# A change to a kernel

A Trainium2 kernel in raw Bass. Each change is traced through the code before it is run; then its result is given, and at the end why.

## The inputs

From the reference program:

~~~python
D_MODEL = 2048
BATCH = 1
SEQ = 256
DEPTH = 2
N_MIXERS = 2
HGRN_EXPAND = 128
HGRN_HEADS = D_MODEL // HGRN_EXPAND
HGRN_F_DIM = HGRN_HEADS * HGRN_EXPAND
HGRN_I_DIM = D_MODEL
HGRN_HEAD_I = HGRN_I_DIM // HGRN_HEADS
CHUNK = 64
CONV_WIDTH = 3
D_FF = 5632
EPS = 1e-6
N_HGRN = (DEPTH + 1) // 2
N_SC = DEPTH // 2
kernel_name = "hgrn2_shortconv_interleaved_trunk"
_drawn_inputs = setup_inputs
def setup_inputs(seed: int = 0) -> dict:
    key = jax.random.key(seed)
    ks = jax.random.split(key, 16)
    f32 = jnp.float32
    def w(k, shape, fan_in):
        return jax.random.normal(k, shape, f32) * (fan_in ** -0.5)
    def gain(k, shape):
        return 1.0 + 0.02 * jax.random.normal(k, shape, f32)
    return {
        "x": jax.random.normal(ks[0], (BATCH, SEQ, D_MODEL), f32),
        "norm_mix": gain(ks[1], (DEPTH, D_MODEL)),
        "norm_ffn": gain(ks[2], (DEPTH, D_MODEL)),
        "hgrn_w_in": w(ks[3], (N_HGRN, D_MODEL, 2 * HGRN_F_DIM + 2 * HGRN_I_DIM), D_MODEL),
        "hgrn_lb_table": 0.1 * jax.random.normal(ks[4], (DEPTH + 1, HGRN_F_DIM), f32),
        "hgrn_out_norm": gain(ks[5], (N_HGRN, HGRN_I_DIM)),
        "hgrn_w_out": w(ks[6], (N_HGRN, HGRN_I_DIM, D_MODEL), HGRN_I_DIM),
        "sc_w_in": w(ks[7], (N_SC, D_MODEL, 3 * D_MODEL), D_MODEL),
        "sc_conv": w(ks[8], (N_SC, CONV_WIDTH, D_MODEL), CONV_WIDTH),
        "sc_w_out": w(ks[9], (N_SC, D_MODEL, D_MODEL), D_MODEL),
        "ffn_w_up": w(ks[10], (DEPTH, D_MODEL, 2 * D_FF), D_MODEL),
        "ffn_conv": w(ks[11], (DEPTH, CONV_WIDTH, 2 * D_FF), CONV_WIDTH),
        "ffn_w_down": w(ks[12], (DEPTH, D_FF, D_MODEL), D_FF),
        "final_norm": gain(ks[13], (D_MODEL,)),
    }
def setup_inputs(seed=0):
    import zlib
    import numpy as np
    out = dict(_drawn_inputs(seed))
    spreads = {}
    factors = {'hgrn_lb_table': 7.612, 'hgrn_out_norm': 3.49, 'final_norm': 7.726, 'norm_ffn': 5.137}
    for name, (base, spread) in spreads.items():
        noise = np.random.default_rng([zlib.crc32(name.encode()), seed]).standard_normal(out[name].shape)
        drawn = base * np.exp(spread * noise) if base else spread * noise
        out[name] = __import__('jax').numpy.asarray(drawn.astype(out[name].dtype))
    for name, factor in factors.items():
        out[name] = (out[name] * factor).astype(out[name].dtype)
    return out
~~~

## The kernel

This version passes the check below. Parts that the changes do not touch are left out, as marked.

~~~python
from contextlib import ExitStack
import concourse.bass as bass
from concourse import mybir
F32 = mybir.dt.float32
F32R = mybir.dt.float32r
U8 = mybir.dt.uint8
ALU = mybir.AluOpType
ACT = mybir.ActivationFunctionType
P = 128
D = 2048
T = 256
FF = 5632
TAPS = 3
EPS = 1e-6
DT = D // P
FT = FF // P
HEADS = 16
TG = 4
GC = TG * P
KC = 2
KW = 4
TW = 2
GW = TW * P
RING = 4
STAGES = 2
SETS = 2
# ... lines 27 to 30 left out
NORM_MIX, NORM_FFN, LB, OUT_NORM = 0, 2 * DT, 4 * DT, 7 * DT
SC_CONV = 8 * DT
FFN_CONV = SC_CONV + TAPS * DT
FFN_ROWS = 2 * TAPS * 2 * FT
PARS = FFN_CONV + FFN_ROWS
class Phase:
    def __init__(self, before, n, groups, k_tiles, scales=0, corrects=True, parts=2):
        self.n, self.groups, self.cpg, self.parts = n, groups, k_tiles // KC, parts
        self.cpi, self.api = groups * self.cpg, groups * parts
# ... lines 40 to 44 left out
        assert self.cpi % RING == 0 and self.c0 % RING == 0 and self.api % SETS == 0
    def steps(self, first, g):
        if self.parts == 1:
            order = [(0, k) for k in range(self.cpg)]
        elif first and g == 0 and self is HGRN_OUT:
            order = [(0, 0), (0, 1), (1, 0), (1, 1), (0, 2), (1, 2), (0, 3), (1, 3)]
        elif first and g == 0 and self.cpg == 8:
            order = [(0, 0), (0, 1), (1, 0), (0, 2), (1, 1), (0, 3), (1, 2), (1, 3)]
        else:
            order = [(part, k) for part in range(2) for k in range(self.cpg // 2)]
        last = self.cpg // self.parts - 1
        return [(part, k, k == 0, k == last) for part, k in order]
    def runs(self, first, g, end):
        single = self.parts == 1 or self is HGRN_IN and first and g == 0
        paired = 0 if single else self.cpg - RUN if self is HGRN_OUT and first and g == 0 else end
        return [range(k, k + RUN) for k in range(0, paired, RUN)] + [range(k, k + 1) for k in range(paired, end)]
HGRN_IN = Phase(None, 4, 4, DT, scales=3)
HGRN_OUT = Phase(HGRN_IN, 2, 2, DT)
UP0 = Phase(HGRN_OUT, 11, 2, DT, scales=2)
DOWN0 = Phase(UP0, 2, 2, FT, corrects=False, parts=1)
SC_IN = Phase(DOWN0, 2, 6, DT, scales=6)
SC_OUT = Phase(SC_IN, 2, 2, DT, corrects=False)
UP1 = Phase(SC_OUT, 11, 2, DT, scales=2)
DOWN1 = Phase(UP1, 2, 2, FT, corrects=False, parts=1)
CHUNKS = DOWN1.c0 + DOWN1.n * DOWN1.cpi
# ... lines 70 to 77 left out
WARM = 16
S_HGRN = S_RS_HGRN + 1
LEVEL, OUTPUT = range(2)
PLAN = [(2, LEVEL, -1), (3, LEVEL, 0), (5, LEVEL, 1), (6, LEVEL, 2), (8, LEVEL, 3), (10, LEVEL, 4),
        (12, LEVEL, 5), (13, LEVEL, 6), (15, LEVEL, 7), (17, OUTPUT, 0)]
V_GROUP = 2
LEAD = 2
HGRN_STAGES = len(PLAN)
RS_AT = 6
LATE_RS_AT = 8
S_RS_OUT = S_HGRN + HGRN_STAGES * HGRN_IN.n
S_RS_UP0 = S_RS_OUT + 1
# ... lines 90 to 96 stand in the diff
    if end > 2:
        with e.Fori(1, end) as i:
            body(i, False)
    elif end == 2:
        body(1, False)
    if peel_last:
        body(phase.n - 1, False)
def trunk(nc, x, parameters, hgrn_w_in, hgrn_w_out, sc_w_in, sc_w_out, ffn_w_up, ffn_w_down, final_norm, identity,
          level_masks, out):
    with ExitStack() as ctx:
        def sb(name, shape, dt=F32):
            return ctx.enter_context(nc.sbuf_tensor(name, shape, dt))
        def sem(name):
            return ctx.enter_context(nc.semaphore(name))
        with nc.sbuf_tensor("act", [P, FT, 2, T], F32R) as act:
            pass
        act_low = sb("act_low", [P, DT, 2, T], F32R)
        scratch_at = ExitStack()
        def scratch(name, shape, dt=F32):
            return scratch_at.enter_context(nc.sbuf_tensor(name, shape, dt))
# ... lines 117 to 125 left out
        x_mirror = scratch("x_mirror", [P, DT, 2, P], F32R)
        sq_mirror = scratch("sq_mirror", [P, 2, P])
        scratch_at.close()
        act_high = sb("act_high", [P, FT - DT, 2, T], F32R)
        h = sb("h", [P, DT, T])
        h_tok = scratch("h_tok", [P, T // P, D])
        final_w = scratch("final_w", [P, D])
        scratch_at.close()
        xn = sb("xn", [P, DT, 2, T], F32R)
# ... lines 135 to 138 left out
        ta = sb("ta", [P, TG, T])
        tb = sb("tb", [P, TG, T])
        sq_acc = sb("sq_acc", [P, 2, T])
        std = sb("std", [P, T + 2])
        rs = sb("rs", [P, T + 2])
        sq_tok = sb("sq_tok", [P, DT // TG, T // P])
# ... lines 145 to 153 left out
        acc = ctx.enter_context(nc.psum_tensor("acc", [P, SETS, TW, 2 * T], F32))
        side = ctx.enter_context(nc.psum_tensor("side", [P, STAGES, TG * T], F32))
# ... lines 156 to 160 left out
        x_loaded = [sem(f"x_loaded{n}") for n in range(DT // TG)]
        par_loaded = sem("par_loaded")
        conv_par_loaded = sem("conv_par_loaded")
        ident_loaded, masks_loaded = sem("ident_loaded"), sem("masks_loaded")
# ... lines 165 to 171 left out
        stage_done = sem("stage_done")
        stage_free = sem("stage_free")
# ... lines 174 to 180 left out
        h_ready = sem("h_ready")
        sq_ready = sem("sq_ready")
        sq_sum = sem("sq_sum")
        input_hi_ready = sem("input_hi_ready")
        xhi_ready = sem("xhi_ready")
        xn_ready = sem("xn_ready")
        mirror_ready = sem("mirror_ready")
        act_ready = sem("act_ready")
        var_ready = sem("var_ready")
        std_ready = sem("std_ready")
        gate_sig = sem("gate_sig")
        conv_ready = sem("conv_ready")
        silu_ready = sem("silu_ready")
# ... lines 194 to 199 stand in the diff
        y_ready = sem("y_ready")
        y_scale = sem("y_scale")
        y_tok_ready = sem("y_tok_ready")
        y_last_ready = sem("y_last_ready")
# ... lines 204 to 209 stand in the diff
            return tokens[..., ::-1]
        def at(i, per, first):
            return i * per + first
        def rows_of(phase, w, k, part, col):
            if phase.parts == 1:
                return w[k * KC * P:(k + 1) * KC * P, bass.ds(col, GC)].rearrange("(k p) n -> p k n", p=P)
            return w[k * KW * P:(k + 1) * KW * P, bass.ds(col + part * GW, GW)].rearrange("(k p) n -> p k n", p=P)
        def raw_slot(phase, c):
            if phase.parts == 1:
                return raw[:, c % RING].rearrange("p a n -> p (a n)").rearrange("p (k n) -> p k n", k=KC)
# ... lines 220 to 225 stand in the diff
                        for kk, (part, k, _, _) in enumerate(phase.steps(first, g)):
                            c = phase.c0 + g * phase.cpg + kk
                            if first and phase is HGRN_IN and g == 0 and kk in X_LOADED_BEFORE:
                                load_x(X_LOADED_BEFORE[kk])
                            if first and phase is HGRN_IN and (g, kk) == (0, LATE_PARAMETERS_BEFORE):
# ... lines 231 to 236 stand in the diff
                            sp.dma_start(raw_slot(phase, c), rows_of(phase, w, k, part, column(i, g))) \
                                .then_inc(w_loaded[c % RING], 16)
                loop(sp, phase, body)
            def load_x(g):
                sp.dma_start(h[:, g * TG:(g + 1) * TG, :], x[:, g * TG:(g + 1) * TG, :]).then_inc(x_loaded[g], 16)
            def load_late_parameters():
                sp.dma_start(par[:, SC_CONV:], parameters[:, SC_CONV:]).then_inc(conv_par_loaded, 16)
                sp.dma_start(masks[:], level_masks).then_inc(masks_loaded, 16)
                sp.dma_start(ident[:], identity).then_inc(ident_loaded, 16)
            def load_first(rows):
                sp.dma_start(raw[:, 0, 0:KW // 2], rows[:, 0:KW // 2]).then_inc(first_rows_loaded, 16)
                sp.dma_start(raw[:, 0, KW // 2:], rows[:, KW // 2:]).then_inc(w_loaded[0], 16)
            sp.dma_start(h[:, 0:TW, :], x[:, 0:TW, :]).then_inc(first_x_loaded, 16)
            stream(HGRN_IN, hgrn_w_in[0], lambda i, g: i * GC + [D, 0, 2 * D, 3 * D][g])
            stream(HGRN_OUT, hgrn_w_out[0], lambda i, g: i * (2 * GC) + g * GC)
            stream(UP0, ffn_w_up[0], lambda i, g: i * GC + g * FF)
            stream(DOWN0, ffn_w_down[0], lambda i, g: i * (2 * GC) + g * GC)
            stream(SC_IN, sc_w_in[0], lambda i, g: i * (2 * GC) + (g // 3) * GC + [D, 2 * D, 0][g % 3])
            stream(SC_OUT, sc_w_out[0], lambda i, g: i * (2 * GC) + g * GC)
            stream(UP1, ffn_w_up[1], lambda i, g: i * GC + g * FF)
            stream(DOWN1, ffn_w_down[1], lambda i, g: i * (2 * GC) + g * GC)
            y = out[0].rearrange("(b p) n -> p b n", p=P)
            for b in range(T // P):
                sp.wait_ge(y_tok_ready, b + 1)
                sp.dma_start(y[:, b, 2 * GC:3 * GC], y_tok[:, b, 2 * GC:3 * GC]).then_inc(y_stored, 16)
                sp.wait_ge(y_last_ready, b + 1)
                sp.dma_start(y[:, b, 3 * GC:], y_tok[:, b, 3 * GC:]).then_inc(y_stored, 16)
            sp.wait_ge(y_stored, 16 * 4 * (T // P))
        @block.gpsimd
        def _(pool):
            for t in (ones, sq_acc, pad):
                nc.gpsimd.memset(t[:], 1.0 if t is ones else 0.0).then_inc(inits, 1)
            nc.gpsimd.memset(a_diag[:], 0.0).then_inc(inits, 1)
        @block.scalar
        def _(act_e):
# ... lines 272 to 277 left out
            def correction(i, phase, g, part, c):
                done = hi_used if phase is HGRN_IN and g == V_GROUP else lo_used
                act_e.wait_ge(done, at(i, phase.cpi, c + 1 + RING))
                a = g * phase.parts + part
                act_e.wait_ge(acc_free, at(i, phase.api, phase.a0 + a + SETS))
                if phase is HGRN_IN and g == V_GROUP:
                    for b in range(T // P):
                        o = nc.scalar.activation(corr[:, b, :], acc[:, a % SETS, b, T:], ACT.Copy,
                                                 scale=rs[:, T + b:T + b + 1])
                else:
                    o = nc.scalar.activation(corr[:], acc[:, a % SETS, :, T:], ACT.Copy)
                o.then_inc(corr_ready, 1)
            def phase_of(phase, pieces, peel_last=False):
                def body(i, first):
                    for g in range(phase.groups):
                        for kk, (part, _, _, ends) in enumerate(phase.steps(first, g)):
                            c = phase.c0 + g * phase.cpg + kk
                            last = isinstance(i, int) and i * phase.cpi + c + RING >= CHUNKS
                            if not last:
                                split(i, phase, c + RING)
                            if ends and phase.corrections:
                                correction(i, phase, g, part, c)
                            pieces(i, first, g, kk)
                loop(act_e, phase, body, peel_last)
# ... lines 302 to 313 left out
            def residual(i, r, part, tile, weight):
                act_e.wait_ge(h_ready, at(i, 4, r + part + 1))
                high_parts(tile + part * TW, weight, TW).then_inc(xhi_ready, 1)
                nc.scalar.activation(ta[:, part * TW:(part + 1) * TW, :], h[:, bass.ds(tile + part * TW, TW), :],
                                     ACT.Square).then_inc(sq_ready, 1)
            def residual_phase(phase, r0, weight, rs_n=None, carry=None):
                def pieces(i, first, g, kk):
                    if carry and first:
                        carry(g, kk)
                    if rs_n is not None and first and (g, kk) == (0, RS_AT):
# ... lines 324 to 326 left out
                    if rs_n is not None and kk == phase.cpg - 1:
                        for part in range(phase.parts):
                            residual(i, r0 + g * phase.parts, part, tile, weight)
                    elif rs_n is None and ends:
                        residual(i, r0 + g * phase.parts, part, tile, weight)
                phase_of(phase, pieces)
            def up_phase(phase, n, rs_n):
                def pieces(i, first, g, kk):
                    if first and (g, kk) == (0, RS_AT):
                        root(rs_n)
                    if (g, kk) == (1, 2):
                        act_e.wait_ge(conv_ready, at(i, 1, n + 1))
                        nc.scalar.activation(ta[:], ta[:], ACT.Silu).then_inc(silu_ready, 1)
                phase_of(phase, pieces)
# ... lines 341 to 359 left out
            def output_steps(i, g, kk):
                if (g, kk) == (0, 0):
                    act_e.wait_ge(scaled_ready, at(i, HGRN_IN.scales, 3))
                    nc.scalar.activation(tb[:], ta[:], ACT.Sigmoid).then_inc(gate_sig, 1)
                if (g, kk) == (0, 3):
                    s = S_HGRN + HGRN_STAGES - 1
                    act_e.wait_ge(act_ready, at(i, 1, 1))
                    nc.scalar.activation(qh[:], side[:, s % STAGES].rearrange("p (j t) -> p j t", j=TG), ACT.Square) \
                        .then_inc(sq_ready, 1)
            def hgrn(i, first, g, kk):
                if first and (g, kk) == (0, X_LATE_AT):
                    input_high_parts(X_LATE)
                if first and g == 0 and kk in SQUARES_AT:
                    n = SQUARES_AT.index(kk)
                    if n >= 2:
                        act_e.wait_ge(sq_sum, n - 1)
                    nc.scalar.activation([ta, tb][n % 2][:], h[:, n * TG:(n + 1) * TG, :], ACT.Square) \
                        .then_inc(sq_ready, 1)
                if first and (g, kk) == (0, HGRN_IN.cpg - 1):
# ... lines 379 to 384 left out
                if (g, kk) in ((1, 0), (2, 0)):
                    act_e.wait_ge(scaled_ready, at(i, HGRN_IN.scales, g))
                    nc.scalar.activation(tb[:], ta[:], ACT.Sigmoid).then_inc(gate_sig, 1)
                if not first:
                    output_steps(i - 1, g, kk)
            phase_of(HGRN_IN, hgrn)
            residual_phase(HGRN_OUT, 0, NORM_FFN, rs_n=1, carry=lambda g, kk: output_steps(HGRN_IN.n - 1, g, kk))
            up_phase(UP0, 0, 2)
            def turned_residual(n):
                for part in range(TG // TW):
                    residual(0, 8 + n * (TG // TW), part, n * TG, NORM_MIX + DT)
            def down(i, first, g, kk):
# ... lines 397 to 399 left out
                if kk != DOWN0.cpg - 1:
                    return
                act_e.wait_ge(lo_used, DOWN0.c0 + (n + 1) * DOWN0.cpg + RING)
                if n:
                    act_e.wait_ge(stage_done, S_DOWN + n)
                for b in range(T // P):
                    o = nc.scalar.activation(sums[:, b], acc[:, (DOWN0.a0 + n) % SETS, b, :], ACT.Copy)
                o.then_inc(acc_free, 1)
            phase_of(DOWN0, down)
            def sc(i, first, g, kk):
                if first and (g, kk) == (0, 0):
                    turned_residual(DT // TG - 1)
                if first and (g, kk) == (0, RS_AT):
                    root(3)
            phase_of(SC_IN, sc)
            residual_phase(SC_OUT, 16, NORM_FFN + DT)
            up_phase(UP1, UP0.n, 4)
            def final(i, first, g, kk):
                if first and (g, kk) == (0, 0):
                    act_e.wait_ge(lo_used, DOWN1.c0 + RING)
                    act_e.dma_start(final_w[:], final_norm.partition_broadcast(P)).then_inc(final_w_loaded, 16)
                    nc.scalar.activation(std[:, 0:1], ones[:, 0:1], ACT.Sqrt)
                if kk == DOWN1.cpg - 1:
                    n = i * DOWN1.groups + g
                    for b in range(T // P):
                        squares(n, b)
                        if n == DT // TG - 1:
                            finish(b)
# ... lines 428 to 434 stand in the diff
                nc.scalar.activation(std[:, b:b + 1], std[:, b:b + 1], ACT.Sqrt).then_inc(std_ready, 1)
                act_e.wait_ge(y_ready, 2 * (T // P))
                act_e.wait_ge(y_scale, b + 1)
                for n in range(2):
                    y = y_tok[:, b, n * GC:(n + 1) * GC]
                    nc.scalar.activation(y, y, ACT.Copy, scale=rs[:, b:b + 1]).then_inc(y_scaled, 1)
                for n in range(2):
                    act_e.wait_ge(y_scaled, 2 * b + n + 1)
                    act_e.dma_start(out[0].rearrange("(b p) n -> p b n", p=P)[:, b, n * GC:(n + 1) * GC],
                                    y_tok[:, b, n * GC:(n + 1) * GC]).then_inc(y_stored, 16)
            phase_of(DOWN1, final, peel_last=True)
        @block.vector
        def _(dve):
# ... lines 448 to 458 left out
            def phase_of(phase, pieces, peel_last=False, ahead=None, into=None):
                def body(i, first):
                    links[2] = 0
                    for g in range(phase.groups):
                        for kk, (part, _, _, ends) in enumerate(phase.steps(first, g)):
                            c = phase.c0 + g * phase.cpg + kk
                            last = isinstance(i, int) and i * phase.cpi + c + RING >= CHUNKS
                            if ahead:
                                ahead(i, first, g, kk)
                            early = first and phase is HGRN_IN and g == 0
                            if early and ends:
                                corrected(i, phase, g, part, into(g))
                            if not last:
                                split(i, phase, c + RING)
                            if ends and phase.corrections and not early:
                                corrected(i, phase, g, part, into(g))
                            pieces(i, first, g, kk)
                    if first:
                        links[1] = links[2]
                    assert links[1] == links[2]
                links[1] = 0
                loop(dve, phase, body, peel_last)
                links[0] += phase.n * links[1]
                links[1] = links[2] = 0
# ... lines 483 to 492 left out
            def rms(n, stage, width=T):
                dve.wait_ge(stage_done, stage + 1)
                v.memset(sq_acc[:], 0.0)
                v.tensor_scalar(std[:, 0:width], side[:, stage % STAGES, 0:width], 1.0 / D, EPS, ALU.mult, ALU.add) \
                    .then_inc(var_ready, 1)
                dve.wait_ge(var_ready, n + 1)
                v.sem_inc(stage_free, 1)
                dve.wait_ge(std_ready, n + 1)
                then(v.reciprocal(rs[:, 0:width], std[:, 0:width]))
            def corrected(i, phase, g, part, dst):
                a = g * phase.parts + part
                dve.wait_ge(corr_ready, at(i, phase.corrections, phase.corr0 + a + 1))
                if phase is HGRN_IN and g == V_GROUP:
                    for b in range(T // P):
                        o = v.scalar_tensor_tensor(
                            out=vt[:, part * TW:(part + 1) * TW, b, :],
                            in0=acc[:, a % SETS, b, 0:T].rearrange("p (c d) -> p c d", d=P), scalar=rs[:, T + b:T + b + 1],
                            in1=corr[:, b, :].rearrange("p (c d) -> p c d", d=P), op0=ALU.mult, op1=ALU.add)
                else:
                    o = v.tensor_tensor(dst[:, part * TW:(part + 1) * TW, :], acc[:, a % SETS, :, 0:T],
                                        corr[:], ALU.add)
                o.then_inc(acc_free, 1)
            def await_corrected(i, phase, g):
                dve.wait_ge(acc_free, at(i, phase.api, phase.a0 + (g + 1) * phase.parts + SETS))
            def scaled(i, phase, g, n, dst):
                await_corrected(i, phase, g)
                v.tensor_tensor(dst, dst, rs[:, None, 0:T].to_broadcast([P, TG, T]), ALU.mult) \
# ... lines 520 to 522 left out
            def add_squares(i, per, n, sums, src):
                dve.wait_ge(sq_ready, at(i, per, n + 1))
                dve.wait_ge(sq_sum, at(i, per, sums))
                v.tensor_tensor(sq_acc[:], sq_acc[:], src, ALU.add).then_inc(sq_sum, 1)
            def low_parts(tile, weight, n=TG):
                for j in range(n):
                    o = v.scalar_tensor_tensor(out=xn[:, bass.ds(tile + j, 1), 1, :], in0=h[:, bass.ds(tile + j, 1), :],
                                               scalar=par[:, bass.ds(weight + tile + j, 1)],
                                               in1=xn[:, bass.ds(tile + j, 1), 0, :].bitcast(F32),
                                               op0=ALU.mult, op1=ALU.subtract)
                o.then_inc(xn_ready, 1)
            def split_act(i, tile, src):
                dst = act[:, bass.ds(tile, TG), :, :]
                link(v.tensor_copy(dst[:, :, 0, :], src), i)
                v.tensor_tensor(dst[:, :, 1, :], src, dst[:, :, 0, :].bitcast(F32), ALU.subtract).then_inc(act_ready, 1)
            late = [0, 0]
            carried = []
            def convolve(link, dst, column, step, tiles=range(TG)):
                for tap in reversed(range(TAPS)):
                    for j in tiles:
                        w = par[:, bass.ds(column + tap * step + j, 1)]
                        src = pad[:, j, tap:tap + T]
                        if tap == TAPS - 1:
                            o = v.tensor_scalar(dst[:, j, :], src, w, None, ALU.mult)
                        else:
                            o = v.scalar_tensor_tensor(out=dst[:, j, :], in0=src, scalar=w, in1=dst[:, j, :],
# ... lines 549 to 556 left out
            def residual_phase(phase, r0, sq0, weight, rs_n=None, rs_stage=None, ahead=None):
                carry = carried.pop() if carried else None
                def pieces(i, first, g, kk):
# ... lines 560 to 566 left out
                    if rs_n is not None and kk == phase.cpg - 1:
                        await_corrected(i, phase, g)
                        link(v.tensor_tensor(tb[:], tb[:], rs[:, None, 0:T].to_broadcast([P, TG, T]), ALU.mult), i)
                        for part in range(phase.parts):
                            dst = h[:, bass.ds(tile + part * TW, TW), :]
                            v.tensor_tensor(dst, dst, tb[:, part * TW:(part + 1) * TW, :], ALU.add).then_inc(h_ready, 1)
                        for part in range(phase.parts):
                            dve.wait_ge(h_ready, at(i, 4, r + part + 1))
                            normed(i, phase, r, sq, part, tile, weight)
                    elif rs_n is None and ends:
# ... lines 577 to 581 left out
                        v.tensor_tensor(dst, dst, acc[:, a % SETS, :, T:], ALU.add).then_inc(h_ready, 1)
                        dve.wait_ge(h_ready, at(i, 4, r + part + 1))
                        v.sem_inc(acc_free, 1)
                        normed(i, phase, r, sq, part, tile, weight)
                phase_of(phase, pieces, ahead=ahead, into=lambda g: tb)
            def up_phase(phase, n, rs_n, rs_stage, conv):
                late_links = 7
                late_base = late[0]
                def late_steps(i, g, kk):
# ... lines 591 to 607 left out
                    else:
                        dst = act[:, bass.ds(i * TG, TG), :, :]
                        v.tensor_tensor(dst[:, :, 1, :], tb[:], dst[:, :, 0, :].bitcast(F32), ALU.subtract) \
                            .then_inc(act_ready, 1)
                        assert late[1] == late_links
                def pieces(i, first, g, kk):
# ... lines 614 to 622 left out
                    if (g, kk) == (1, 1):
                        convolve(lambda ins: link(ins, i), ta, conv + i * TG, 2 * FT, (2, 3)).then_inc(conv_ready, 1)
# ... lines 625 to 640 left out
            v.sem_inc(lo_ready, RING)
            v.sem_inc(acc_free, SETS)
            v.sem_inc(stage_free, STAGES)
# ... lines 644 to 661 left out
            def level_operands(i, m):
# ... lines 663 to 668 left out
                if n == P:
                    v.tensor_tensor(kl[:, buf], kh[:, :, 0:P], suf[:, :, 0:P], ALU.mult).then_inc(qk_ready, 1)
# ... lines 671 to 692 left out
            def take_stage(i, stage):
                s = S_HGRN + stage
                _, _, m = PLAN[stage]
                src = side[:, s % STAGES]
# ... lines 697 to 710 left out
                o.then_inc(stage_free, 1)
# ... lines 712 to 716 left out
            def output_steps(i, g, kk):
                if g:
                    return
                if kk == 0:
                    late[1] = 0
                    dve.wait_ge(stage_done, at(i, HGRN_STAGES, S_HGRN + HGRN_STAGES - 1))
                    v.sem_inc(stage_seen, 1)
# ... lines 724 to 727 left out
                if kk == 2:
                    s = S_HGRN + HGRN_STAGES - 1
                    o_t = side[:, s % STAGES].rearrange("p (j t) -> p j t", j=TG)
                    dve.wait_ge(stage_done, at(i, HGRN_STAGES, s + 1))
# ... lines 732 to 738 left out
                    v.tensor_tensor(dst[:, :, 1, :], tb[:], dst[:, :, 0, :].bitcast(F32), ALU.subtract) \
                        .then_inc(act_ready, 1)
            def output_sums(i, g, kk):
# ... lines 742 to 744 left out
                v.sem_inc(stage_free, 1)
                late_link(i, v.tensor_tensor(sq_acc[:], sq_acc[:], qh[:, 0:2, :], ALU.add))
                v.tensor_tensor(sq_acc[:], sq_acc[:], qh[:, 2:4, :], ALU.add).then_inc(sq_sum, 1)
                assert late[1] == late_links
            def last_take(i, g, kk):
                for stage, (after, what, _) in enumerate(PLAN):
                    if what == LEVEL and g * HGRN_IN.cpg + kk - 2 * HGRN_IN.cpg == after + 2:
                        dve.wait_ge(stage_free, at(i, HGRN_STAGES, S_HGRN + stage + 1 + STAGES))
            def hgrn(i, first, g, kk):
                n = g * HGRN_IN.cpg + kk - 2 * HGRN_IN.cpg
                if first and (g, kk) == (0, X_LATE_AT):
                    input_low_parts(X_LATE)
                if first and g == 0 and kk in SQUARES_AT:
                    n_sq = SQUARES_AT.index(kk)
                    dve.wait_ge(sq_ready, n_sq + 1)
                    src = [ta, tb][n_sq % 2]
                    then(v.tensor_tensor(sq_acc[:], sq_acc[:], src[:, 0:2, :], ALU.add))
                    then(v.tensor_tensor(sq_acc[:], sq_acc[:], src[:, 2:4, :], ALU.add))
                    if n_sq == DT // TG - 1:
                        then(v.tensor_copy(sq_mirror[:], mirrored(sq_acc[:, :, P:])))
                    v.sem_inc(sq_sum, 1)
                if first and (g, kk) == (0, last):
                    rms(0, S_RS_HGRN, T + 2)
                if kk == last and g != V_GROUP:
                    scaled(i, HGRN_IN, g, min(g, V_GROUP), ta[:])
# ... lines 770 to 773 left out
                if (g, kk) == (1, 0):
                    dve.wait_ge(gate_sig, at(i, 3, 1))
                    for j in range(TG):
                        c = bass.ds(i * TG + j, 1)
                        o = v.tensor_scalar(fpre[:, j, :], tb[:, j, :], one_less_lb[:, c], lb[:, c], ALU.mult, ALU.add)
                    link(o, i)
                    v.tensor_scalar(kh[:], fpre[:], -1.0, 1.0, ALU.mult, ALU.add)
                    v.tensor_scalar(kl[:, 1], mirrored(fpre[:, :, P:]), -1.0, 1.0, ALU.mult, ALU.add)
                if not first:
                    output_sums(i - 1, g, kk)
                if n == 0:
                    dve.wait_ge(gate_sig, at(i, 3, 2))
                    v.scalar_tensor_tensor(out=qh[:], in0=ta[:], scalar=float(P) ** -0.5, in1=tb[:],
                                           op0=ALU.mult, op1=ALU.mult).then_inc(qk_ready, 1)
                    dve.wait_ge(qk_ready, at(i, 1 + len(LEVELS), 1))
            def levels(i, first, g, kk):
# ... lines 790 to 792 left out
                n = g * HGRN_IN.cpg + kk - 2 * HGRN_IN.cpg
                done = [stage for stage, (after, what, _) in enumerate(PLAN) if what == LEVEL and n == after + 1]
                for stage in done:
                    dve.wait_ge(stage_done, at(i, HGRN_STAGES, S_HGRN + stage + 1))
                    v.sem_inc(stage_seen, 1)
# ... lines 798 to 803 left out
                for stage in done:
                    take_stage(i, stage)
            phase_of(HGRN_IN, hgrn, ahead=levels, into=lambda g: ta)
# ... lines 807 to 812 left out
            up_phase(UP0, 0, 2, S_RS_UP0, FFN_CONV)
            finish_up0 = carried.pop()
            def turned_residual(n):
                s, r = S_DOWN + n, 8 + n * (TG // TW)
                dve.wait_ge(stage_done, s + 1)
                for part in range(TG // TW):
                    dst = h[:, n * TG + part * TW:n * TG + (part + 1) * TW, :]
                    v.tensor_tensor(dst, dst, side[:, s % STAGES, part * TW * T:(part + 1) * TW * T]
                                    .rearrange("p (j t) -> p j t", t=T), ALU.add).then_inc(h_ready, 1)
                dve.wait_ge(h_ready, r + TG // TW)
                v.sem_inc(stage_free, 1)
                for part in range(TG // TW):
                    normed(0, DOWN0, r, r + 8, part, n * TG, NORM_MIX + DT)
# ... lines 826 to 831 left out
            phase_of(DOWN0, down)
            def sc(i, first, g, kk):
                if first and (g, kk) == (0, 0):
                    turned_residual(DT // TG - 1)
# ... lines 836 to 838 left out
                if g % 3 == 2 and kk == 0:
                    link(convolve(lambda ins: link(ins, i), tb, SC_CONV + tile, DT), i)
                if kk != last:
                    return
                if g % 3 == 0:
                    scaled(i, SC_IN, g, g, ta[:])
                elif g % 3 == 1:
# ... lines 846 to 848 left out
                    link(v.tensor_tensor(u, u, ta[:], ALU.mult), i)
                else:
                    scaled(i, SC_IN, g, g, ta[:])
                    await_scaled(i, SC_IN, g)
                    link(v.tensor_tensor(tb[:], ta[:], tb[:], ALU.mult), i)
                    split_act(i, tile, tb[:])
            phase_of(SC_IN, sc, into=lambda g: pad[:, :, TAPS - 1:] if g % 3 == 1 else ta)
            residual_phase(SC_OUT, 16, 24, NORM_FFN + DT)
            up_phase(UP1, UP0.n, 4, S_RS_UP1, FFN_CONV + TAPS * 2 * FT)
            carry = carried.pop()
            def final(i, first, g, kk):
                n = i * DOWN1.groups + g
# ... lines 861 to 874 stand in the diff
                    then(v.tensor_tensor(sq_part[:], sq_part[:], sq_tok[:, 2], ALU.add))
                    then(v.tensor_scalar(sq_part[:], sq_part[:], 1.0 / D, EPS, ALU.mult, ALU.add))
                if kk != DOWN1.cpg - 1:
                    return
                if n == DT // TG - 1:
                    for b in range(T // P):
# ... lines 881 to 886 stand in the diff
                    dve.wait_ge(final_w_loaded, 16)
                for b in range(T // P):
# ... lines 889 to 905 stand in the diff
                dve.wait_ge(std_ready, 6 + b)
                v.reciprocal(rs[:, b:b + 1], std[:, b:b + 1]).then_inc(y_scale, 1)
                dve.wait_ge(y_scale, b + 1)
# ... lines 909 to 915 stand in the diff
        def _(pe):
            mm = nc.tensor.matmul
            def stage(s, steps, i=0, per=0):
                pe.wait_ge(stage_free, at(i, per, s + 1))
                for step in steps:
                    o = step(side[:, s % STAGES])
                o.then_inc(stage_done, 1)
            def turn(src, column, n=P):
                return lambda to: nc.tensor.transpose(to[:, column:column + n], src, ident[0:n, 0:n])
            def token_sums(column):
                blocks = (sq_acc[:, :, 0:P], sq_mirror[:])
                return [lambda to, b=b, j=j: mm(to[:, column + b:column + b + 1], blocks[b][:, j],
                                                ones[:, 0:1], start=(j == 0), stop=(j == 1))
                        for b in range(T // P) for j in range(2)]
            def sum_squares(n, s, tokens_too=False):
                pe.wait_ge(sq_sum, SQUARES_BY[n])
                stage(s, [lambda to, j=j: mm(to[:, 0:T], ones[:], sq_acc[:, j, :], start=(j == 0), stop=(j == 1))
                          for j in range(2)] + (token_sums(T) if tokens_too else []))
            def feature_highs(to, c, src, k, begin, second_half=None):
                w = w_parts[:, c % RING]
                for q in range(KW):
                    if second_half and q == KW // 2:
                        second_half()
                    for j in range(TW):
                        o = mm(to[:, j, :], w[:, q, 0, j * P:(j + 1) * P],
                               src[:, k * KW + q, :, :].rearrange("p n t -> p (n t)"), start=begin and q == 0,
                               stop=False, skip_group_check=True)
                o.then_inc(hi_used, 1)
            def feature_lows(to, c, src, k, end):
                w = w_parts[:, c % RING]
                for q in range(KW):
                    for j in range(TW):
                        o = mm(to[:, j, T:], w[:, q, 1, j * P:(j + 1) * P], src[:, k * KW + q, 0, :], start=False,
                               stop=end and q == KW - 1, skip_group_check=True)
                o.then_inc(lo_used, 1)
            def x_block(src, t, n, b):
                return x_mirror[:, t, n] if b else src[:, t, n, 0:P]
            def token_boths(to, c, src, k, begin):
                w = w_parts[:, c % RING]
                for q in range(KW):
                    for b in range(T // P):
                        o = mm(to[:, b, :], x_block(src, k * KW + q, 0, b), w[:, q].rearrange("p n d -> p (n d)"),
                               start=begin and q == 0, stop=False, skip_group_check=True)
                o.then_inc(lo_used, 1)
            def token_highs(to, c, src, k, end):
                w = w_parts[:, c % RING]
                for q in range(KW):
                    for b in range(T // P):
                        o = mm(to[:, b, T:], x_block(src, k * KW + q, 1, b), w[:, q, 0, :], start=False,
                               stop=end and q == KW - 1, skip_group_check=True)
                o.then_inc(hi_used, 1)
            def wide_tokens(to, c, src, k, begin, end, blocks=range(T // P)):
                w = w_parts[:, c % RING]
                for q in range(KC):
                    t = k * KC + q
                    hi, lo = (w[:, 2 * q:2 * q + 2, n, :] for n in range(2))
                    for b in blocks:
                        x_hi, x_lo = (src[:, t, n, b * P:(b + 1) * P] for n in range(2))
                        bank = to[:, b, :]
                        mm(bank, x_hi, hi, start=begin and q == 0, stop=False)
# ... lines 976 to 978 left out
            def last_chunks(to, c0, src, steps):
                for b in range(T // P):
                    for n, (_, k, begin, end) in enumerate(steps):
# ... lines 982 to 984 left out
                        low, high = wide_tokens(to, c0 + n, src, k, begin, end, [b])
# ... lines 986 to 993 left out
            def phase_of(phase, src, ready, ready0, per=1, rs=None, pieces=None, carry=None, rs_at=(0, RS_AT)):
                def between(i, first, g, kk):
                    if carry and first:
                        carry(g, kk)
                    if first and rs and (g, kk) == rs_at:
                        sum_squares(*rs)
                    if pieces:
                        pieces(i, first, g, kk)
                def body(i, first):
                    for g in range(phase.groups):
                        seen = 0
                        steps = phase.steps(first, g)
                        ends_here = phase is DOWN1 and i == DOWN1.n - 1 and g == DOWN1.groups - 1
                        for run in phase.runs(first, g, phase.cpg - RING * ends_here):
                            chunks = []
                            for kk in run:
                                part, k, begin, end = steps[kk]
                                c = phase.c0 + g * phase.cpg + kk
                                a = g * phase.parts + part
                                if begin:
# ... lines 1014 to 1025 left out
                                to = acc[:, a % SETS]
                                if phase.parts == 1:
                                    pe.wait_ge(lo_ready, at(i, phase.cpi, c + 1 + RING))
                                    low, high = wide_tokens(to, c, src, k, begin, end)
                                    low.then_inc(lo_used, 1)
                                    high.then_inc(hi_used, 1)
                                elif phase is HGRN_IN and g == V_GROUP:
# ... lines 1033 to 1035 left out
                                    token_boths(to, c, src, k, begin)
                                else:
                                    feature_highs(to, c, src, k, begin, await_second_half if halves else None)
# ... lines 1039 to 1044 left out
                            for c, to, k, end in chunks:
                                if phase is HGRN_IN and g == V_GROUP:
                                    token_highs(to, c, src, k, end)
                                else:
                                    pe.wait_ge(lo_ready, at(i, phase.cpi, c + 1 + RING))
                                    feature_lows(to, c, src, k, end)
                            between(i, first, g, run[-1])
                        if ends_here:
                            last_chunks(acc[:, g % SETS], CHUNKS - RING, src, steps[-RING:])
                loop(pe, phase, body)
            pe.sem_inc(hi_used, RING)
            pe.sem_inc(lo_used, RING)
            pe.wait_ge(inits, 1)
            for _ in range(WARM):
                mm(side[:, 0, 0:P], ones[:], ones[:], start=True, stop=True)
            def output(i, g, kk):
                if (g, kk) != (0, 1):
                    return
                pe.wait_ge(acc_free, at(i, HGRN_IN.api, (V_GROUP + 1) * HGRN_IN.parts + SETS))
                pe.wait_ge(stage_free, at(i, HGRN_STAGES, S_HGRN + HGRN_STAGES - 1 + STAGES))
                steps = []
                for j in range(TG):
                    for b, a, col, begin, end in ((0, a_diag[:, j, 0], 0, j % 2 == 0, True),
                                                  (0, a_off[:, j], P, False, False),
                                                  (1, a_diag[:, j, 1], P, False, True)):
                        steps.append(lambda to, j=j, b=b, a=a, col=col, begin=begin, end=end: mm(
                            to[:, j * T + col:j * T + col + P], vt[:, j, b], a, start=begin, stop=end,
                            skip_group_check=True))
                stage(S_HGRN + HGRN_STAGES - 1, steps, i, HGRN_STAGES)
            def hgrn(i, first, g, kk):
                if not first:
                    output(i - 1, g, kk)
                n = g * HGRN_IN.cpg + kk - 2 * HGRN_IN.cpg
                for s, (after, what, m) in enumerate(PLAN):
# ... lines 1079 to 1090 left out
                    stage(S_HGRN + s, steps, i, HGRN_STAGES)
            G = DT // TG
            phase_of(HGRN_IN, xn, xn_ready, 0, 2, (0, S_RS_HGRN, True), hgrn, rs_at=divmod(LATE_RS_AT, HGRN_IN.cpg))
            phase_of(HGRN_OUT, act, act_ready, 0, 1, (1, S_RS_OUT), carry=lambda g, kk: output(HGRN_IN.n - 1, g, kk))
            phase_of(UP0, xn, xn_ready, 2 * G, 2, (2, S_RS_UP0))
            def turn_sums(n):
                pe.wait_ge(acc_free, DOWN0.a0 + n + 1 + SETS)
                pe.wait_ge(ident_loaded, 16)
                stage(S_DOWN + n, [turn(sums[:, b, j * P:(j + 1) * P], j * T + b * P)
                                   for j in range(TG) for b in range(T // P)])
            def turn_down(i, first, g, kk):
                n = i * DOWN0.groups + g
                if kk == 0 and n:
                    turn_sums(n - 1)
            def turn_last(g, kk):
                if (g, kk) == (0, 0):
                    turn_sums(DT // TG - 1)
            phase_of(DOWN0, act, act_ready, G, pieces=turn_down)
# ... lines 1109 to 1122 stand in the diff
    import numpy as np
    import concourse.bacc as bacc
    from concourse.bass_utils import run_bass_kernel_spmd
    nc = bacc.Bacc("TRN2", target_bir_lowering=False, num_devices=1)
    x = np.asarray(inputs["x"]).reshape(T, DT, P)
    rows = [np.asarray(inputs[name]).reshape(-1, P) for name in _PARAMETERS]
    arrays = {"in_x": np.ascontiguousarray(x.transpose(2, 1, 0)),
              "in_parameters": np.ascontiguousarray(np.concatenate(rows, axis=0).T)}
    arrays.update({f"in_{name}": np.ascontiguousarray(inputs[name]) for name in _WEIGHTS})
    s, t = np.arange(P)[:, None], np.arange(P)[None, :]
    pairs = [((s // (2 * n) == t // (2 * n)) & (s // n % 2 == 0))[:, np.arange(P) // n % 2 == 1] for n in LEVELS[:-1]]
    arrays["in_identity"] = np.eye(P, dtype=np.float32)
    arrays["in_level_masks"] = np.concatenate([m[::turn] for m in [s == t] + pairs for turn in (1, -1)],
# ... lines 1136 to 1140 left out
~~~

## The check

Each version is built for the chip and then run in the instruction-level simulator with its race detector on. The run must end, and the outputs must be finite and agree with the reference within bounds. A version can fail by a data race, a semaphore race, a deadlock, NaN or inf, wrong values, a read of memory that it has not written, or a refusal by the build. The simulator fills memory that was never written with NaN and refuses most reads of bytes that still belong to an earlier tile.

## Change 1, to the kernel above

~~~diff
--- before.py
+++ after.py
@@ -90,7 +90,9 @@
 S_DOWN = S_RS_UP0 + 1
 S_RS_SC = S_DOWN + DT // TG
 S_RS_UP1, S_H = S_RS_SC + 1, S_RS_SC + 2
-TURN_H_AT = [6, 9, 12, 15]
+QUARTER = P // 4
+TURN_H_AT = [5, 6, 12, 15]
+MOVE_H_AT = [14, 18, 22, 26]
 def loop(e, phase, body, peel_last=False):
     body(0, True)
     end = phase.n - peel_last
@@ -194,6 +196,7 @@
         qk_ready = sem("qk_ready")
         final_w_loaded = sem("final_w_loaded")
         h_turned = sem("h_turned")
+        h_moved = sem("h_moved")
         sum_ready = sem("sum_ready")
         sq_tok_ready = sem("sq_tok_ready")
         first_block_done = sem("first_block_done")
@@ -204,6 +207,10 @@
         y_scaled = sem("y_scaled")
         y_stored = sem("y_stored")
         sums = tb[:].rearrange("p j t -> p (j t)").rearrange("p (b n) -> p b n", b=T // P)
+        def by_feature(t):
+            return t.rearrange("p (a j f) -> p j a f", a=4, f=QUARTER)
+        def features(t):
+            return t.rearrange("p (j a f) -> p j a f", a=4, f=QUARTER)
         y_tok = h[:].rearrange("p j t -> p (j t)").rearrange("p (b n) -> p b n", b=T // P)
         block = ctx.enter_context(nc.Block())
         def mirrored(tokens):
@@ -220,6 +227,13 @@
             return raw[:, c % RING]
         @block.sync
         def _(sp):
+            def move_h(m, a):
+                src = [ta, tb][m % 2][a * QUARTER:(a + 1) * QUARTER].rearrange("p j t -> p (j t)") \
+                    .rearrange("p (b q n) -> p b q n", q=4, n=P)
+                first = m * GC + a * P
+                for q in range(4):
+                    sp.dma_start(h_tok[q * QUARTER:(q + 1) * QUARTER, :, first:first + P], src[:, :, q, :]) \
+                        .then_inc(h_moved, 16)
             def stream(phase, w, column):
                 def body(i, first):
                     for g in range(phase.groups):
@@ -231,6 +245,13 @@
                                 load_late_parameters()
                             sp.wait_ge(lo_ready, at(i, phase.cpi, c + 1))
                             sp.sem_inc(loads_begun, 1)
+                            if first and phase is DOWN1:
+                                for m, begin in enumerate(MOVE_H_AT):
+                                    a = g * phase.cpg + kk - begin
+                                    if a == 0:
+                                        sp.wait_ge(h_turned, m + 1)
+                                    if 0 <= a < 4:
+                                        move_h(m, a)
                             if first and c == 0:
                                 load_first(rows_of(phase, w, k, part, column(i, g)))
                                 continue
@@ -428,7 +449,7 @@
             def squares(n, b):
                 act_e.wait_ge(sum_ready, n * (T // P) + b + 1)
                 nc.scalar.activation(ta[:, 2 * b:2 * b + 2, :].rearrange("p j t -> p (j t)"),
-                                     h_tok[:, b, n * GC:(n + 1) * GC], ACT.Square,
+                                     (y_tok if n == DT // TG - 1 else h_tok)[:, b, n * GC:(n + 1) * GC], ACT.Square,
                                      accum_out=sq_tok[:, n, b:b + 1]).then_inc(sq_tok_ready, 1)
             def finish(b):
                 act_e.wait_ge(var_ready, 6 + b)
@@ -861,14 +882,14 @@
                 cols = slice(n * GC, (n + 1) * GC)
                 if first:
                     carry(g, kk)
-                if first and g == 0 and kk - 1 in TURN_H_AT:
-                    m = TURN_H_AT.index(kk - 1)
-                    dve.wait_ge(stage_done, S_H + m + 1)
-                    v.tensor_copy(h_tok[:, :, m * GC:(m + 1) * GC],
-                                  side[:, (S_H + m) % STAGES].rearrange("p (b n) -> p b n", b=T // P)) \
-                        .then_inc(h_turned, 1)
-                    dve.wait_ge(h_turned, m + 1)
-                    v.sem_inc(stage_free, 1)
+                if first and g == 0 and kk in TURN_H_AT:
+                    m = TURN_H_AT.index(kk)
+                    if m == 1:
+                        dve.wait_ge(act_ready, 2 * (DT // TG) + UP0.n + UP1.n)
+                    if m >= 2:
+                        dve.wait_ge(h_moved, 16 * 16 * (m - 1))
+                    v.transpose([ta, tb][m % 2][:].rearrange("p j t -> p (j t)"),
+                                h[:, m * TG:(m + 1) * TG, :].rearrange("p j (b n) -> p b j n", n=QUARTER)).then_inc(h_turned, 1)
                 if (n, kk) == (DT // TG - 1, RING):
                     dve.wait_ge(sq_tok_ready, n * (T // P))
                     then(v.tensor_tensor(sq_part[:], sq_tok[:, 0], sq_tok[:, 1], ALU.add))
@@ -881,6 +902,8 @@
                         finish(n, g, b, cols)
                     return
                 dve.wait_ge(hi_used, DOWN1.c0 + (n + 1) * DOWN1.cpg + RING)
+                if n == 0:
+                    dve.wait_ge(h_moved, 16 * 16 * (DT // TG))
                 for b in range(T // P):
                     add_down(g, b, cols)
                 if n == 0:
@@ -889,17 +912,20 @@
                     dve.wait_ge(sum_ready, n * (T // P) + b + 1)
                     if b == T // P - 1:
                         v.sem_inc(acc_free, 1)
-                    v.tensor_tensor(y_tok[:, b, cols], h_tok[:, b, cols], final_w[:, cols], ALU.mult) \
+                    v.tensor_tensor(features(y_tok[:, b, cols]), by_feature(h_tok[:, b, cols]), features(final_w[:, cols]),
+                                    ALU.mult) \
                         .then_inc(y_ready, 1)
             def add_down(g, b, cols):
-                v.tensor_tensor(h_tok[:, b, cols], h_tok[:, b, cols], acc[:, g % SETS, b, :], ALU.add) \
+                v.tensor_tensor(by_feature(h_tok[:, b, cols]), by_feature(h_tok[:, b, cols]), features(acc[:, g % SETS, b, :]),
+                                ALU.add) \
                     .then_inc(sum_ready, 1)
             def finish(n, g, b, cols):
                 if b == 0:
                     dve.wait_ge(first_block_done, 1)
                 else:
                     dve.wait_ge(hi_used, CHUNKS + RING)
-                add_down(g, b, cols)
+                v.tensor_tensor(features(y_tok[:, b, cols]), by_feature(h_tok[:, b, cols]),
+                                features(acc[:, g % SETS, b, :]), ALU.add).then_inc(sum_ready, 1)
                 dve.wait_ge(sq_tok_ready, n * (T // P) + b + 1)
                 v.scalar_tensor_tensor(out=std[:, b:b + 1], in0=sq_tok[:, n, b:b + 1], scalar=1.0 / D,
                                        in1=sq_part[:, b:b + 1], op0=ALU.mult, op1=ALU.add).then_inc(var_ready, 1)
@@ -909,7 +935,7 @@
                 dve.wait_ge(y_ready, n * (T // P))
                 y = y_tok[:, b, 2 * GC:3 * GC]
                 v.tensor_scalar(y, y, rs[:, b:b + 1], None, ALU.mult).then_inc(y_tok_ready, 1)
-                v.scalar_tensor_tensor(out=y_tok[:, b, cols], in0=h_tok[:, b, cols], scalar=rs[:, b:b + 1],
+                v.scalar_tensor_tensor(out=y_tok[:, b, cols], in0=y_tok[:, b, cols], scalar=rs[:, b:b + 1],
                                        in1=final_w[:, cols], op0=ALU.mult, op1=ALU.mult).then_inc(y_last_ready, 1)
             phase_of(DOWN1, final, True)
         @block.tensor
@@ -1109,14 +1135,7 @@
             phase_of(SC_IN, xn, xn_ready, 4 * G, 2, (3, S_RS_SC), carry=turn_last)
             phase_of(SC_OUT, act, act_ready, G + UP0.n)
             phase_of(UP1, xn, xn_ready, 6 * G, 2, (4, S_RS_UP1))
-            def turn_h(g, kk):
-                if g == 0 and kk in TURN_H_AT:
-                    n = TURN_H_AT.index(kk)
-                    pe.wait_ge(ident_loaded, 16)
-                    pe.wait_ge(h_ready, 6 * G)
-                    stage(S_H + n, [turn(h[:, n * TG + j, b * P:(b + 1) * P], (b * TG + j) * P)
-                                    for b in range(T // P) for j in range(TG)])
-            phase_of(DOWN1, act, act_ready, 2 * G + UP0.n, carry=turn_h)
+            phase_of(DOWN1, act, act_ready, 2 * G + UP0.n)
 _WEIGHTS = ["hgrn_w_in", "hgrn_w_out", "sc_w_in", "sc_w_out", "ffn_w_up", "ffn_w_down", "final_norm"]
 _PARAMETERS = ["norm_mix", "norm_ffn", "hgrn_lb_table", "hgrn_out_norm", "sc_conv", "ffn_conv"]
 def kernel(**inputs):
~~~

### Trace

1. Hunks in order.
- Constants: `QUARTER` = 32, `TURN_H_AT` = [5, 6, 12, 15], new `MOVE_H_AT` = [14, 18, 22, 26].
- New semaphore `h_moved`; new views `by_feature` and `features`.
- `move_h`: the SP queue copies 32-partition bands of `ta`/`tb` into `h_tok`. It is called inside `stream` for DOWN1.
- `squares`: the last column group reads `y_tok` instead of `h_tok`.
- `final`: a `v.transpose` of `h` into `ta`/`tb` replaces the PSUM copy; new waits on `act_ready` and `h_moved`.
- `add_down`, the `y_tok` product and `finish` use permuted views.
- PE: `turn_h` and its carry are removed.

2. Layout. Is the permutation consistent? The transpose input is p, b(8), j(4), n(32), so 32x32 blocks give out[32a+n, (b8·4+j)·32+f] = h[32a+f, m·4+j, 32·b8+n]. In `move_h`, `"p (b q n) -> p b q n"` with q=4, n=128 splits b8 = 4b+q. Band a goes to `h_tok[q*QUARTER:...]`, at column `m * GC + a * P` + 32j+f. Token 128b+32q+n lands on partition 32q+n, as wanted. `by_feature` reads (a j f) as j, a, f, and feature 128j+32a+f is the order of `features`. The values agree, and all 4·4·4 moves cover 128 partitions x 2 x 2048, so `h_tok` is fully written.

3. Operands. The transpose is in 32x32 blocks from SBUF to SBUF, which is the VectorE form that the Trainium skill describes on its VectorE page. Its input has three free dims, and `by_feature` also has three, which fits the three 3-D patterns of a two-tensor instruction. The moves take partitions from dim 0 alone on both sides. The transpose output is flat, 1024 wide, against an 8x4x32 input; the counts match at 1024. How the builder compares these shapes is not printed.

4. `h_tok` shares space with `xn` through `scratch`. Can a move land while UP1 matmuls read `xn`? The move waits `h_turned, m + 1`, which DVE raises in DOWN1 at kk = 5, after the UP1 corrections. Each correction waits `corr_ready`, and ACT raises that after `lo_used`. The chain from PE closes this.

5. `ta` and `tb` before turns 0 and 1. At kk = 6 the wait `act_ready, 2 * (DT // TG) + UP0.n + UP1.n` is 8+22 = 30, the total of all act groups, and the last UP1 split that reads `tb` raises it. At which kk the carried late steps issue is in left-out lines, so neither this wait nor the readiness of `ta` at kk = 5 can be closed further.

6. Deadlock over the stream. SP at position p waits `lo_ready` for c+1, and the first RING were given, so chunk p−4 must be split; that happens at DVE/ACT position p−8.
- m=0: SP at 14 needs position 6; turn 0 is at 5.
- m=1: SP at 18 needs position 10; turn 1 is at 6.
- DVE at 12 needs 256 from `h_moved`. SP issues the last of those sixteen DMAs at 17, which needs position 9.
- DVE at 15 needs 512, issued by SP position 21, which needs position 13.
- m=2 at 22 needs turn 2 (position 12) and split position 14; m=3 at 26 needs turn 3 and position 18.
- The n=0 end wait of 1024 needs SP position 29, so split position 21, which comes before the wait.
No cycle appears.

7. Does `dve.wait_ge(h_moved, 16 * 16 * (m - 1))` really mean that the m−2 moves are done? For m=2 the value is 256, the sum of sixteen DMAs of group 0. All groups increment the one semaphore. Group 1 starts at SP position 18, gated by `h_turned` ≥ 2 (DVE position 6) and by split position 10. Both precede the DVE wait at position 12, so group 1 may be in flight before that wait passes. Nothing on SP waits for group 0 to complete between positions 17 and 18.

8. Following that: the DMA page of the Trainium skill says that a DMA's +16 arrives as separate increments from engines that finish independently, that completion is not FIFO per issuing engine, and that two in-flight DMAs sharing a semaphore can satisfy the earlier wait early. With 32-partition transfers k = 16. One engine can stand at 17 DMAs and another at 15, and the count is still 256 while a band of group 0 is unfinished. So different increments can meet the wait. Its purpose is to protect `ta`: turn 2 overwrites it while group 0's move may still read it.

9. Does m=3 fare the same? The value is 512 at position 15. Group 2 is gated by `h_turned` ≥ 3 at position 12 and split position 14, so it too can be issued before that wait passes. The same defect covers `tb`. The final wait of 1024 is the total of all 64 DMAs, so it is sound.

10. Remaining places. `y_tok` aliases `h`; its first write follows the 1024 wait, and that implies every transpose finished reading `h`. `squares` writes `ta` only after `sum_ready`, which also follows it. In `finish`, `y_tok` is written with `sum_ready`, ACT squares it, then DVE waits `sq_tok_ready` before the in-place product; ordered. Removing `turn_h` takes its stages and the matching DVE `stage_done` waits and `stage_free` increments together; no later stage is printed.

11. Weighing. The sole fault that the printed lines show is the shared `h_moved` with partial counts at m=2 and m=3. It is met first as a wait that increments of the next group can satisfy. The same fault viewed through memory is a write to `ta` unordered with a DMA read, which ranks second. Arithmetic, layout and progress look right. The forecast is a semaphore race at the 256 wait.

Verdict before the run: it fails with a semaphore race (chance of passing: 22 in 100).

### Result

The version failed with a semaphore race.

~~~text
SemaphoreRace: DVE (I-6995) waits for semaphore $148 h_moved >= 256, which can be met by SP (I-1667) (incremented it to 208), SP (I-1668) (incremented it to 224), SP (I-1669) (incremented it to 240), SP (I-1670) (incremented it to 256) and also by SP (I-1676) (incremented it to 288), SP (I-1677) (incremented it to 304), SP (I-1678) (incremented it to 320), SP (I-1682) (incremented it to 336): on hardware the wait may pass after either.
~~~

## Trying a fix

Steps 7 to 9 found it: DVE (I-6995) is turn 2's wait for `h_moved` >= 256, met by group 0 (I-1670) or also by group 1 (I-1676 to I-1682). Each buffer needs its own count; one semaphore per parity of `m` also mends the 512 wait.

~~~diff
--- before.py
+++ after.py
@@ -197,5 +197,5 @@
         final_w_loaded = sem("final_w_loaded")
         h_turned = sem("h_turned")
-        h_moved = sem("h_moved")
+        h_moved = [sem(f"h_moved{n}") for n in range(2)]
         sum_ready = sem("sum_ready")
         sq_tok_ready = sem("sq_tok_ready")
@@ -234,5 +234,5 @@
                 for q in range(4):
                     sp.dma_start(h_tok[q * QUARTER:(q + 1) * QUARTER, :, first:first + P], src[:, :, q, :]) \
-                        .then_inc(h_moved, 16)
+                        .then_inc(h_moved[m % 2], 16)
             def stream(phase, w, column):
                 def body(i, first):
@@ -888,5 +888,5 @@
                         dve.wait_ge(act_ready, 2 * (DT // TG) + UP0.n + UP1.n)
                     if m >= 2:
-                        dve.wait_ge(h_moved, 16 * 16 * (m - 1))
+                        dve.wait_ge(h_moved[m % 2], 16 * 16)
                     v.transpose([ta, tb][m % 2][:].rearrange("p j t -> p (j t)"),
                                 h[:, m * TG:(m + 1) * TG, :].rearrange("p j (b n) -> p b j n", n=QUARTER)).then_inc(h_turned, 1)
@@ -904,5 +904,6 @@
                 dve.wait_ge(hi_used, DOWN1.c0 + (n + 1) * DOWN1.cpg + RING)
                 if n == 0:
-                    dve.wait_ge(h_moved, 16 * 16 * (DT // TG))
+                    for moved in h_moved:
+                        dve.wait_ge(moved, 16 * 16 * 2)
                 for b in range(T // P):
                     add_down(g, b, cols)
~~~

Each wait for 256 now needs all sixteen moves of one group. The next increments of that semaphore follow `h_turned` 3 or 4, which DVE raises after the wait. The two closing waits for 512 take each semaphore's whole total. No wait position moves, so progress should hold. One more semaphore is used. The remaining risk is a hidden fault: the carried late steps that use `ta` and `tb`, or the transpose's operand shapes. Chance of passing: 80 in 100.

The patched version passed the check.

The run confirms that the patched version passes the check; it was not run on a chip. The patch cures the fault: each 256 now takes the whole total of one group, and the next group on that semaphore cannot be issued until DVE has passed the wait. It uses one more semaphore and gives up no overlap. The edits ran only together, so no hunk is proven alone. The printed lines show no other place to mend.

## Why change 1 failed

The rule that decides the case is that each engine posts its own +1, so two DMAs in flight on one semaphore can satisfy the earlier wait early. It comes from the Trainium skill's DMA page. Before the change no DMA filled `h_tok`: PE alone raised `stage_done`, in order, and DVE did the copy.

A chip would be exposed too, because the transpose could overwrite `ta` while a move still reads it; that corruption is not run.

The trace in hindsight. The forecast was right. Step 7 decided it, finding that group 1 can be issued before the 256 wait passes; step 8 supplied the per-engine increments. Both hold.

Step 9's like fault at 512 is not named by the message. The patched version has neither, since `h_moved[1]` is awaited at 256.

Step 5 rested on left-out late steps and step 3 left the builder's shape check open. The patched version keeps the transpose and the `act_ready` wait, so its pass settles both for the check.

To carry over. When DMAs of several buffers count on one semaphore, check for each intermediate wait whether the next buffer's DMAs can be issued both before that wait passes and before the DMAs that it counts have completed. If they can, the count does not prove the earlier buffer is free. Increments ordered after the wait, or after the increments that it counts, are safe.
